# A change to a kernel

A Trainium2 kernel in raw Bass. Each change is traced through the code before it is run; then its result is given, and at the end why.

## The inputs

From the reference program:

~~~python
D_MODEL = 1024
BATCH = 1
SEQ = 512
DEPTH = 1
GLA_HEADS = 4
GLA_DK = 128
GLA_DV = 256
GLA_GATE_RANK = 16
GLA_TAU = 16.0
GLA_CHUNK = 64
NSA_HEADS = 8
NSA_GROUPS = 2
NSA_REP = NSA_HEADS // NSA_GROUPS
NSA_DH = 64
NSA_CMP_LEN = 32
NSA_CMP_STRIDE = 16
NSA_SLC_LEN = 64
NSA_N_SEL = 16
NSA_WINDOW = 512
NSA_Q_BLOCK = 128
D_FF = 2816
RMS_EPS = 1e-6
NEG = -1e30
GLA_QK_W = GLA_HEADS * GLA_DK
GLA_V_W = GLA_HEADS * GLA_DV
NSA_Q_W = NSA_HEADS * NSA_DH
NSA_KV_W = NSA_GROUPS * NSA_DH
NSA_GATE_W = NSA_HEADS * 3
IN_SPLITS = (GLA_QK_W, GLA_QK_W, GLA_V_W, GLA_V_W, GLA_GATE_RANK,
             NSA_Q_W, NSA_KV_W, NSA_KV_W, NSA_KV_W, NSA_KV_W, NSA_KV_W, NSA_KV_W,
             NSA_GATE_W, D_MODEL, D_MODEL)
IN_WIDTH = 4 * GLA_QK_W // 2 + 2 * GLA_V_W + GLA_GATE_RANK + NSA_Q_W + 6 * NSA_KV_W + NSA_GATE_W + 2 * D_MODEL
GRID_W = 64
D_MIX = D_MODEL
D_CONV = D_MIX // 2
D_ATTN = D_MIX - D_CONV
HEAD_DIM = 64
N_HEADS = D_ATTN // HEAD_DIM
CONV_WIDTH = 31
def setup_inputs(seed=0):
    out = dict(first_inputs(seed))
    for name, value in second_inputs(seed + 1).items():
        if name != "x":
            out[name + "_2"] = value
    return out
def setup_inputs(seed=0):
    import zlib
    import numpy as np
    out = dict(_drawn_inputs(seed))
    spreads = {}
    factors = {'nsa_cmp_pe_k': 8.0,
     'norm1_g_2': 8.0,
     'q_norm_g_2': 8.0,
     'k_norm_g_2': 8.0,
     'rpb_2': 8.0,
     'dw_bias_2': 20.001,
     'conv_ln_g_2': 29.197,
     'conv_ln_b_2': 31.276,
     'norm2_g_2': 5.865}
    for name, (base, spread) in spreads.items():
        noise = np.random.default_rng([zlib.crc32(name.encode()), seed]).standard_normal(out[name].shape)
        drawn = base * np.exp(spread * noise) if base else spread * noise
        out[name] = jnp.asarray(drawn.astype(out[name].dtype))
    for name, factor in factors.items():
        out[name] = (out[name] * factor).astype(out[name].dtype)
    return out
~~~

## The kernel

This version passes the check below. Parts that the changes do not touch are left out, as marked.

~~~python
import functools
from contextlib import ExitStack
import numpy as np
import concourse.bass as bass
from concourse import mybir
ALU = mybir.AluOpType
ACT = mybir.ActivationFunctionType
F32 = mybir.dt.float32
F32R = mybir.dt.float32r
I32 = mybir.dt.int32
AX = mybir.AxisListType
P = 128
S = 512
# ... lines 14 to 23 left out
NH, NG, DH = 8, 2, 64
# ... lines 25 to 27 left out
NCP = 32
# ... lines 29 to 97 left out
CT_COLS = [("ident", P), ("ones", P), ("sel", KD * NACH), ("reset", S), ("causal64", P), ("bias0", S), ("bias1", S),
           ("biasc", TT * NG * NCP), ("maskc", TT * NG * NCP)]
CT_AT, _n = {}, 0
for _name, _w in CT_COLS:
    CT_AT[_name] = (_n, _w)
    _n += _w
NCT = _n
def constants():
    c = np.zeros((P, NCT), np.float32)
    def put(name, a):
        at, w = CT_AT[name]
# ... lines 109 to 111 left out
    put("ones", np.ones((P, P)))
    put("sel", np.arange(NACH)[None, None] == 2 * np.arange(KD)[None, :, None] + (p // DH)[:, :, None])
    t = np.arange(S)[None]
    put("reset", np.broadcast_to((t % CH != 0), (P, S)))
# ... lines 116 to 121 left out
    n = np.arange(NCP)
    q = np.arange(TT)[None, :, None] * P + p[:, :, None]
    dc = (CST * n + CL - 1)[None, None] - q
    ok = (dc <= 0) & (n < NCMP)[None, None]
    put("biasc", np.stack([np.where(ok, dc, NEG) * 2.0 ** -(g * NR + 1) for g in range(NG)], 2))
    put("maskc", np.stack([ok] * NG, 2))
    return c
def grid_bias(rpb):
    out = np.full((QC, GR, 3, NH, KC, GR), NEG, np.float32)
    for pat, i in enumerate((0, 1, 3)):
        for c in range(QC):
            col = QC * i + c
            first = min(max(col - NAC // 2, 0), GW - NAC)
            k0, b0 = first - KEY_BASE[i], first - col + NAC - 1
            for r in range(GR):
                out[c, r, pat, :, k0:k0 + NAC] = rpb[:, GR - 1 - r:2 * GR - 1 - r, b0:b0 + NAC].transpose(0, 2, 1)
    return out.reshape(P, 3, NH, KC * GR)
def two_blocks_kernel(nc, A):
    with ExitStack() as ctx:
        def sb(name, shape, dt=F32, scope=ctx):
            return scope.enter_context(nc.sbuf_tensor(name, shape, dt))
        sems = {}
        def sem(name):
# ... lines 145 to 150 stand in the diff
        head_roots_ = sb("head_roots", [P, 3, 4 * TT])
        sb("to_a_row", [P, ROW - (FIRST // 4 + NCT + -(-NPV // 8) * 8 + 64) % ROW])
        xT = sb("xT", [P, KD, S])
        raw = sb("raw", [P, 2, CW])
        wH = sb("wH", [P, 2, CW], F32R)
        wL = sb("wL", [P, 2, CW], F32R)
        aH = sb("aH", [P, KD, S], F32R)
        aL = sb("aL", [P, KD, S], F32R)
        sq = sb("sq", [P, 2, S])
        tmp = sb("tmp", [P, 2, S])
        nx = sb("nx", [P, S])
        nr = sb("nr", [P, S])
        with ExitStack() as over:
            keys_too = sb("keys_too", [P, S], F32R, over)
        nt_ = sb("nt_", [P, S])
        ssum = sb("ssum", [P, S])
        sc1 = ExitStack()
        with ExitStack() as over:
            sb("under_keys", [P, MISC, S], F32, over)
            keys = sb("keys", [P, KWT + 1 - MISC, S], F32R, over)
        pj = sb("pj", [P, 35, S], F32, sc1)
        kcT = sb("kcT", [P, NCP], F32, sc1)
        vcS = sb("vcS", [NG * NCP, P], F32, sc1)
# ... lines 174 to 181 left out
        kcx = sb("kcx", [P, NG, 2 * NCP], F32R, sc1)
        with ExitStack() as early:
# ... lines 184 to 190 left out
        with ExitStack() as gla:
            bT = sb("bT", [P, GH, S], F32, gla)
            qe = sb("qe", [P, S], F32, gla)
            ke = sb("ke", [P, S], F32, gla)
            kd = sb("kd", [P, S], F32, gla)
            kdS = sb("kdS", [P, TT, P], F32, gla)
            vS = sb("vS", [P, TT, DV], F32, gla)
            attnT = sb("attnT", [P, TT, P], F32, gla)
            st = sb("st", [P, NCH - 1, DV], F32, gla)
            dec = sb("dec", [P, NCH], F32, gla)
        with ExitStack() as nsa:
            sb("bT_kept", [P, GH, S], F32, nsa)
            qst = sb("qst", [P, 2, NG, S], F32R, nsa)
            pS = sb("pS", [P, 2, NG, S], F32, nsa)
            pT = sb("pT", [P, NG, S], F32, nsa)
            scS = sb("scS", [P, TT, NG, NCP], F32, nsa)
            cmx = sb("cmx", [P, TT, NG], F32, nsa)
            nmx = sb("nmx", [P, 2, 2, NG], F32, nsa)
            rsum = sb("rsum", [P, 2, 2, NG], F32, nsa)
# ... lines 210 to 215 stand in the diff
            onL = sb("onL", [P, KD // 2, S], F32R, mrg)
        rs4 = [sq[:, 0, :], sq[:, 1, :], ssum[:], spare[:]]
        v_by_token = pj[:, GV:GV + 2 * TT, :].rearrange("p (t a) s -> p t (a s)", t=TT)
        sg = pj[:, 0:KD, :]
        sgn = pj[:, KD:2 * KD, :]
        zT = pj[:, KD:2 * KD, :]
        sc1.close()
        with ExitStack() as ffn:
            fH = sb("fH", [P, KF, S], F32R, ffn)
            fL = sb("fL", [P, KF, S], F32R, ffn)
            z2T = sb("z2T", [P, KD, S], F32, ffn)
        with ExitStack() as sc2:
            pk = sb("pk", [P, 8, S], F32, sc2)
            up_ = sb("up", [P, 4, S + 2 * HP + 2], F32, sc2)
            yT = sb("yT", [P, 4, S], F32, sc2)
            VS = sb("VS", [P, 2, TT, 2, P], F32, sc2)
            bmk = sb("bmk", [P, 3, NH, KC * GR], F32, sc2)
            p2 = sb("p2", [P, 3, 2, GR * KC], F32, sc2)
            pT2 = sb("pT2", [P, 3, S], F32, sc2)
# ... lines 235 to 249 left out
        B = [ctx.enter_context(nc.psum_tensor(f"bank{i}", [P, S], F32)) for i in range(8)]
# ... lines 251 to 254 left out
        def cst(name):
            at, w = CT_AT[name]
            return ct[:, at:at + w]
        def vec(name, i=0):
            return pv[:, PV_AT[name] + i:PV_AT[name] + i + 1]
        ident, ones = cst("ident"), cst("ones")
        biasg = [cst("bias0"), cst("bias1")]
        biasc = cst("biasc").rearrange("p (i g n) -> p i g n", g=NG, n=NCP)
        maskc = cst("maskc").rearrange("p (i g n) -> p i g n", g=NG, n=NCP)
        TANH_AT = {1: (0, 1), 3: (2, 3), 5: (4, 5), 7: (6, 7)}
        SILU_AT = {2: (0, 1), 4: (2, 3), 7: (4, 5), 8: (6, 7)}
        WINDOWS = ((), ((0, 0), (0, 2)), ((0, 1), (1, 1)), ((0, 3),), ((1, 0), (1, 2)), ((1, 3),))
        PER_R = len(WINDOWS)
        NSTEPS = [(r, j) for r in range(NR) for j in range(PER_R)]
        HEADS_OF_R = NG * sum(len(w) for w in WINDOWS)
        def windows(j):
            at, out = 0, []
            for br, i in WINDOWS[j]:
                out.append((br, i, slice(at, at + (i + 1) * P)))
# ... lines 274 to 283 left out
            if len(WINDOWS[j]) == 1:
                return gview_of(r)[:, 1 + br, i:i + 1, :]
            return gview_of(r)[:, 1 + br, i:last[1] + 1:last[1] - i, :] if last[0] == br else gview_of(r)[:, 1 + br:2 + last[0], i, :]
        def gview_of(r):
            return gates[:].rearrange("p i (g r b) -> p r b i g", g=NG, r=NR)[:, r]
        def upd_bank(c):
            half = (c // 2) % 2
            return (B[6], B[7], B[4], B[2])[2 * (c // 4) + c % 2][:, half * DV:(half + 1) * DV]
        ALPHA_BANK = (4, 5, 4, 6)
        R_UNITS = (3, 5, 8)
        M_UNITS = (4, 4, 8, 4, 6, 6)
        M_LAST = (4, 4, 8, 4, 5, 4)
        M_DRAIN = (1, 2)
        M_DONE = (1, 2, 4, 5)
        OG_ROOM = KD - sum(M_DRAIN)
        MBANK = (1, 7)
        SBANK, TBANK, OBANK = (2, 3), (0, 4), (5, 6)
        def over_slot(n):
            return keys[:, n - MISC, :]
        KX = {(0, 0, 0): over_slot(KCT), (0, 1, 0): over_slot(VCT), (0, 1, 1): over_slot(VST), (0, 0, 1): over_slot(KST),
# ... lines 304 to 309 stand in the diff
        def in1_bank(t):
            return {4: 6, 5: 7, 6: 5, 7: 4}.get(t, t % NBANK)
        def gu1_bank(t):
            return {4: 6, 5: 7, 6: 5, 7: 4}.get(t, (PH["gu1"].t0 + t) % NBANK)
        block = ctx.enter_context(nc.Block())
        @block.sync
        def _(sp):
            def load(c_slot, c_wait, block0):
                if c_wait is not None:
                    sp.wait_ge(sem("w_lo"), c_wait)
                sp.dma_start(raw[:, c_slot, :], A["w"][:, bass.ds(block0 * P, CW)])\
                    .then_inc(sem(f"w_landed{c_slot}"), 16)
            def grid_bias(n):
                sp.dma_start(bmk[:, n // 2, (n % 2) * 4:(n % 2) * 4 + 4, :], A["bias"][:, n // 2, (n % 2) * 4:(n % 2) * 4 + 4, :])\
                    .then_inc(sem("bias_landed"), 16)
            for p in PH.values():
                n4 = p.nt // 4
                if p.c0 == 0:
                    def x_tiles(kt, n):
                        sp.dma_start(xT[:, kt:kt + n, :], A["x"][kt * P:(kt + n) * P, :].rearrange("(a p) s -> p a s", p=P))\
# ... lines 330 to 337 left out
                    sp.dma_start(ct[:, 0:2 * P], A["ct"][:, 0:2 * P]).then_inc(sem("ones_landed"), 16)
# ... lines 339 to 360 left out
        def _(pool):
            def low(c_slot, n):
                pool.wait_ge(sem("w_hi"), n)
                pool.tensor_tensor(wL[:, c_slot, :], raw[:, c_slot, :], wH[:, c_slot, :].bitcast(F32),
                                   ALU.subtract).then_inc(sem("w_lo"), 1)
# ... lines 366 to 374 left out
            pool.tensor_tensor(wL[:, 0, 0:HALF], raw[:, 0, 0:HALF], wH[:, 0, 0:HALF].bitcast(F32), ALU.subtract)\
                .then_inc(sem("first_lo"), 1)
            pool.wait_ge(sem("w_hi"), 1)
            pool.tensor_tensor(wL[:, 0, HALF:CW], raw[:, 0, HALF:CW], wH[:, 0, HALF:CW].bitcast(F32), ALU.subtract)\
# ... lines 379 to 426 left out
        def _(act):
            act.dma_start(pv[:], A["pv"]).then_inc(sem("pv_landed"), 16)
            act.preload_act_table_set("natural_log_exp_and_others")
            def high(c_slot, landed, used):
# ... lines 431 to 433 left out
                act.activation(wH[:, c_slot, :], raw[:, c_slot, :], ACT.Copy).then_inc(sem("w_hi"), 1)
            def ahead(p, j, it=0, last=False):
# ... lines 436 to 442 left out
                act.activation(wH[:, s, :], raw[:, s, :], ACT.Copy).then_inc(sem("w_hi"), 1)
            def ahead_beside(p, j, it, per):
# ... lines 445 to 447 left out
                act.activation(wH[:, s, :], raw[:, s, :], ACT.Copy).then_inc(sem("w_hi"), 1)
# ... lines 449 to 487 left out
            def high_of_x(use, gain, ready=None, norm=None, beside=False, kts=range(KD)):
                for kt in kts:
                    if ready is not None:
                        act.wait_ge(sem(ready), kt + 1)
                    act.activation(aH[:, kt, :], xT[:, kt, :], ACT.Copy, scale=vec(gain, kt))\
# ... lines 493 to 497 left out
            def load_constants(part):
                a, b = ((2 * P + (NCT - 2 * P) * (part + u) // 3) for u in range(2))
                act.dma_start(ct[:, a:b], A["ct"][:, a:b]).then_inc(sem("ct_landed"), 16)
# ... lines 501 to 504 left out
            def high_of_first(kt):
                act.wait_ge(sem(f"x_landed{kt if kt < 2 else kt // 2 * 2}"), 16)
                act.activation(aH[:, kt, :], xT[:, kt, :], ACT.Copy, scale=vec("g_mix_pre", kt)).then_inc(sem("h1_hi"), 1)
# ... lines 508 to 513 left out
            act.activation(wH[:, 0, 0:HALF], raw[:, 0, 0:HALF], ACT.Copy).then_inc(sem("first_hi"), 1)
# ... lines 515 to 517 left out
            act.activation(wH[:, 0, HALF:CW], raw[:, 0, HALF:CW], ACT.Copy).then_inc(sem("w_hi"), 1)
# ... lines 519 to 557 left out
            act.activation(alpha_w[0:ALPHA_ROWS], wa2, ACT.Copy).then_inc(sem("alpha_split"), 1)
            for row in ALPHA_AT[0:2]:
                act.activation(alpha_x[row:row + 32], pj[0:32, MISC, :], ACT.Copy).then_inc(sem("alpha_split"), 1)
# ... lines 561 to 565 left out
            def high_of_keys(br):
                for g, rows in enumerate(group_rows):
                    for half in (rows, group_rows[1 - g]):
                        act.activation(KX[br, g, 0][half], KSRC[br][rows], ACT.Copy).then_inc(sem("keys_hi"), 1)
# ... lines 570 to 600 left out
            def values_of_gla(h):
                act.activation(vS[:], v_by_token[:, :, bass.ds(h * DV, DV)], ACT.Copy).then_inc(sem("gla_vS"), 1)
            def head_of_gla(h, more):
                act.wait_ge(sem("gla_kdT"), h + 1)
                act.activation(kdS[:], B[4][:].rearrange("p (t e) -> p t e", t=TT), ACT.Copy)\
# ... lines 606 to 613 left out
            def queries(r):
                for g, rows in enumerate(group_rows):
                    act.activation(qst[rows, r % 2, g, :], pj[rows, NQ + r, :], ACT.Copy, scale=DH ** -0.5 * 2.0 ** r)\
# ... lines 617 to 639 left out
                act.preload_act_table_set("exp_and_others")
            def tanh_of_r(n):
                act.wait_ge(sem("bank_free"), NBANK + PH["mgn"].t0)
                if n >= 2:
                    act.wait_ge(sem("r_silu"), n - 1)
                act.activation(tmp[:, n % 2, :], pj[:, GRR + n, :], ACT.Tanh, scale=0.5).then_inc(sem("r_tanh"), 1)
            def probabilities(r, j):
                k = r * (PER_R - 1) + j - 1
                done = maxima_before(r, j)
                for g in range(NG):
                    for u, (_, _, cols) in enumerate(windows(j)):
                        done += 1
                        act.wait_ge(sem("nsa_max"), done)
                        p = pS[:, k % 2, g, cols]
                        act.activation(p, p, ACT.Exp, scale=-1.0, bias=nmx[:, k % 2, u, g:g + 1],
                                       accum_out=rsum[:, k % 2, u, g:g + 1]).then_inc(sem("nsa_exp"), 1)
            def over_sums(r, j):
                k = r * (PER_R - 1) + j - 1
                act.wait_ge(sem("nsa_gsc"), k + 1)
                for g in range(NG):
# ... lines 660 to 665 stand in the diff
            for s, (r, j) in enumerate(NSTEPS):
                if j == 0:
                    act.wait_ge(sem("cmp_sub"), r + 1)
                    act.activation(scS[:], scS[:], ACT.Exp, scale=2.0 ** -r).then_inc(sem("cmp_exp"), 1)
                else:
                    if j - 1 in M_DONE and s != 2:
                        ahead_beside(PH["mgn"], M_DONE.index(j - 1), r, 4)
                    probabilities(r, j)
                if s == 1:
                    ahead_beside(PH["mgn"], 0, 0, 4)
                if j == 0 and r:
# ... lines 677 to 682 stand in the diff
                    tanh_of_r(n)
                if j == 2 and r:
                    heads_out(r - 1)
                if j == 3 and r < NR - 1:
                    queries(r + 1)
            act.wait_ge(sem("gla_fin"), 2 * GH)
            act.wait_ge(sem("og_room"), 1)
            for kt in range(KD):
                if kt == OG_ROOM:
                    act.wait_ge(sem("chunk_done"), PH["mgn"].c0 + 2 * KD)
                act.activation(aH[:, kt, :], pj[:, GRR + kt, :], ACT.Copy).then_inc(sem("og_hi"), 1)
            ahead_beside(PH["mgn"], 3, NR - 1, 4)
            heads_out(NR - 1)
            def gate(dst, tiles):
                act.wait_ge(sem("bank_free"), NBANK + PH["mgn"].t0 + tiles)
                act.activation(dst, dst, ACT.Sigmoid).then_inc(sem("gates_mix"), 1)
            def gate_and_split():
                gate(sgn, 2 * KD)
                act.wait_ge(sem("nsa_out"), NR)
                for kt in range(KD // 2):
                    act.activation(onH[:, kt, :], pj[:, NQ + kt, :], ACT.Copy).then_inc(sem("on_hi"), 1)
            gemm(PH["pg"], mid=(lambda: gate(sg, KD), gate_and_split))
            def high_mix(it, t):
                act.wait_ge(sem("pn_mix"), it * 4 + (t + 1))
                act.activation(aH[:, bass.ds(it * 4 + t, 1), :], B[(PH["pn"].t0 + t) % NBANK][:].unsqueeze(1), ACT.Copy)\
# ... lines 708 to 721 left out
            def swiglu(p, before, norm, by_k=False):
# ... lines 723 to 725 left out
                def high_f(it, j):
                    act.wait_ge(sem("ff_f"), it * 2 + (before + j + 1))
                    act.activation(fH[:, bass.ds(it * 2 + j, 1), :], tmp[:, j, :].unsqueeze(1), ACT.Copy)\
# ... lines 729 to 787 left out
            def head_roots_wide(pp):
                act.wait_ge(sem("qk_root"), pp + 1)
                for of in range(2):
                    act.activation(hwide[:, of].rearrange("p t (h d) -> p t h d", h=2),
                                   hroot[:, 2 * TT * of:2 * TT * (of + 1)].rearrange("p (t h) -> p t h", h=2).unsqueeze(3)
                                   .to_broadcast([P, TT, 2, DH]),
                                   ACT.Copy, scale=(DH ** -0.5, 1.0)[of]).then_inc(sem("qk_wide"), 1)
# ... lines 795 to 799 left out
            def over_sums(s):
                act.wait_ge(sem("na_rec"), s + 1)
                for hf in range(2):
                    act.activation(p2[:, s % 3, hf, :], p2[:, s % 3, hf, :], ACT.Copy, scale=rs2[:, s, hf:hf + 1])\
                        .then_inc(sem("na_p"), 1)
            def values(pp, half):
                act.wait_ge(sem("na_VT"), 2 * pp + half + 1)
                if pp >= 2:
                    act.wait_ge(sem("na_pv"), TT * (pp - 1))
                act.activation(VS[:, pp % 2, 2 * half:2 * half + 2],
                               B[6 if pp < 3 else 4][:].rearrange("p (i v d) -> p i v d", i=2, v=2), ACT.Copy).then_inc(sem("na_VS"), 1)
            def taps(u0, n):
                for u in range(u0, u0 + n):
                    act.wait_ge(sem("conv_add"), u)
                    act.activation(tmp[:, u % 2, :], up[:, 3, u:u + S], ACT.Copy, scale=pv[:, w + u:w + u + 1])\
                        .then_inc(sem("conv_mul"), 1)
            def conv_out(n):
# ... lines 817 to 819 left out
                act.activation(yT[:, TAP_CHANNELS[n], :], B[7][:], ACT.Copy).then_inc(sem("conv_out"), 1)
            def high_out(pp):
                act.wait_ge(sem("na_pv"), TT * (pp + 1))
                act.activation(rows_first(mH[:, pp, :]), columns_first(B[5][:]), ACT.Copy).then_inc(sem("na_hi"), 1)
# ... lines 824 to 873 left out
            def high_of_conv(j):
                act.wait_ge(sem("conv_silu"), j + 1)
                act.activation(aH[:, j, :], yT[:, j, :], ACT.Copy, scale=0.5).then_inc(sem("conv_hi"), 1)
# ... lines 877 to 905 left out
            def square_and_high(t):
# ... lines 907 to 909 left out
                act.activation(aH[:, (t + 4) % KD, :], xT[:, t, :], ACT.Copy, scale=vec("g_norm2", t)).then_inc(sem("h4_hi"), 1)
# ... lines 911 to 924 left out
        def _(pe):
            def tile_products(p, it, base, tiles, H, L, first=None, mid=None, turn=0, after=None, order=None, alone=None, idle=False):
                for t in range(tiles):
# ... lines 928 to 932 left out
                    for k in range(p.k):
# ... lines 934 to 941 left out
                        block_ = slice(b * P, (b + 1) * P) if order is None else slice(order[k] * P, (order[k] + 1) * P)
# ... lines 943 to 964 left out
                    if k == 0:
                        pe.wait_ge(sem("bank_free"), it * per + (NBANK + p.t0 + t - ago))
                        pe.wait_ge(sem("w_lo"), it * per + (p.c0 + t + 1))
                    hi, lo = wH[:, s, k * P:(k + 1) * P], wL[:, s, k * P:(k + 1) * P]
                    pe.matmul(bank[:], hi, aH[:, k, :], start=(k == 0), stop=False)
                    pe.matmul(bank[:], hi, aL[:, k, :], start=False, stop=False)
                    mm = pe.matmul(bank[:], lo, aH[:, k, :], start=False, stop=(k == KD - 1))
                    if k == KD - 1:
                        mm.then_inc(sem("chunk_done"), 1)
                return mm
            def token_sums(out, src, start, stop):
                for t in range(TT):
                    mm = pe.matmul(out[:, t:t + 1], src[:, t * P:(t + 1) * P], ones[:, 0:1], start=start and t == 0, stop=stop,
                                   skip_group_check=True)
                return mm
            def total_with_last(used, bank):
                pe.wait_ge(sem("sq_used"), used - 1)
                token_sums(bank, ssum, True, False).then_inc(sem("sq_used"), 1)
                pe.wait_ge(sem("sq_ready"), used)
# ... lines 984 to 990 stand in the diff
                    mm = pe.transpose(bank[:, t * P:(t + 1) * P], root[:, t:t + 1].to_broadcast([P, P]), ident)
                mm.then_inc(sem("root_spread"), 1)
            def total(used, bank):
                pe.wait_ge(sem("sq_used"), used)
                pe.matmul(bank[:], ones, ssum[:], start=True, stop=True).then_inc(sem("sum_ready"), 1)
            pe.wait_ge(sem("zeros"), 1)
            for _ in range(2):
                mm = pe.matmul(B[7][:], tmp[:, 0, 0:P], tmp[:, 0, :], start=True, stop=True, skip_group_check=True)
            mm.then_inc(sem("zeros_done"), 1)
            p = PH["in1"]
            def group(g, tiles=4, **kw):
                tile_products(p, 0, 4 * g, tiles, aH, aL, **kw)
            pe.wait_ge(sem("bank_free"), NBANK)
            for k in range(KD):
                s = k // 2 % 2
                blocks_ = [slice((k % 2 * 4 + t) * P, (k % 2 * 4 + t + 1) * P) for t in range(4)]
                pe.wait_ge(sem("h1_hi"), k + 1)
                if k == 0:
                    pe.wait_ge(sem("first_hi"), 1)
# ... lines 1010 to 1041 left out
            def values_by_token(g, ks=range(KD)):
                for k in ks:
                    q = p.c0 + 4 * g + k // 2
                    s, cols = q % 2, slice(k % 2 * S, (k % 2 + 1) * S)
                    if k % 2 == 0:
                        pe.wait_ge(sem("w_lo"), q + 1)
                    for t in range(TT):
                        if k == 0:
                            pe.wait_ge(sem("bank_free"), p.t0 + 4 * g + t + 1)
                        bank, tokens = B[(p.t0 + 4 * g + t) % NBANK], slice(t * P, (t + 1) * P)
# ... lines 1052 to 1079 left out
            for g in range(NG):
                r = slice(g * DH, (g + 1) * DH)
# ... lines 1082 to 1089 left out
            def head_of_gla(h, ago):
# ... lines 1091 to 1100 left out
                for t in range(TT):
                    c = slice(t * P, (t + 1) * P)
# ... lines 1103 to 1110 left out
                for c in range(NCH - 1):
                    r = slice((c % 2) * CH, (c % 2) * CH + CH)
# ... lines 1113 to 1117 left out
                for e in range(2):
                    ec = slice(e * P, (e + 1) * P)
                    for t in range(TT):
                        pe.matmul(B[e][:, t * P:(t + 1) * P], vS[:, t, ec], attnT[:, t, :], start=True, stop=(t == 0),
                                  skip_group_check=True)
                        for c in (2 * t, 2 * t + 1):
                            if c:
                                cc = slice(c * CH, (c + 1) * CH)
                                mm = pe.matmul(B[e][:, cc], st[:, c - 1, ec], qe[:, cc], start=False, stop=True,
                                               skip_group_check=True)
# ... lines 1128 to 1130 left out
                pe.matmul(B[6][:], ones, sq[:, 0, :], start=True, stop=True).then_inc(sem("gla_ms"), 1)
# ... lines 1132 to 1135 left out
            rows = [slice(g * DH, (g + 1) * DH) for g in range(NG)]
# ... lines 1137 to 1143 left out
            def scores(s, r, j):
# ... lines 1145 to 1151 left out
                if j == 0:
                    for g in range(NG):
                        for i in range(TT):
                            mm = pe.matmul(B[SBANK[g]][:, i * 2 * NCP:(i + 1) * 2 * NCP], qst[:, r % 2, g, i * P:(i + 1) * P],
# ... lines 1156 to 1164 left out
            def turned(r, j):
                if j == 0:
                    if r:
                        pe.wait_ge(sem("nsa_pTS"), r * T_OF_R)
                    pe.wait_ge(sem("cmp_p"), r + 1)
                    for i in range(TT):
                        mm = pe.transpose(B[TBANK[0]][0:NG * NCP, i * P:(i + 1) * P],
                                          scS[:, i, :, :].rearrange("p g n -> p (g n)"), ident)
                    mm.then_inc(sem("nsa_pT"), 1)
                    return
                k = r * (PER_R - 1) + j - 1
                pe.wait_ge(sem("nsa_pTS"), r * T_OF_R + 1 + (j - 1) * NG)
                for g in range(NG):
                    pe.wait_ge(sem("nsa_p"), heads_before(r, j) + (g + 1) * len(WINDOWS[j]))
                    for n in range(TT):
                        mm = pe.transpose(B[TBANK[g]][:, n * P:(n + 1) * P], pS[:, k % 2, g, n * P:(n + 1) * P], ident)
                    mm.then_inc(sem("nsa_pT"), 1)
            def values(r, j):
                out = B[OBANK[r % 2]]
                pe.wait_ge(sem("nsa_pTS"), r * T_OF_R + 1 + j * NG)
# ... lines 1185 to 1191 stand in the diff
                    for g in range(NG):
                        mm = pe.matmul(out[rows[g], i * P:(i + 1) * P], vv[br][:, kt, rows[g]], pT[:, g, n * P:(n + 1) * P],
                                       start=False, stop=(br == 1 and kt == i), skip_group_check=True)
                mm.then_inc(sem("nsa_pv"), 1)
            pe.wait_ge(sem("bank_free"), NBANK + PH["mgn"].t0)
            for s in range(len(NSTEPS) + 2):
                if s == 0:
                    pe.wait_ge(sem("gla_raw"), GH)
                    scores(0, 0, 0)
                    gate_products(M_UNITS[0])
                elif s < len(NSTEPS):
                    scores(s, *NSTEPS[s])
                    if s == 1:
                        pe.wait_ge(sem("gla_head"), GH + 1)
                    gate_products((M_LAST if NSTEPS[s][0] == NR - 1 else M_UNITS)[NSTEPS[s][1]])
                elif s == len(NSTEPS):
                    gate_products(M_DRAIN[0])
                if s >= 2:
                    values(*NSTEPS[s - 2])
                if 1 <= s <= len(NSTEPS):
# ... lines 1212 to 1223 left out
            for k in range(KD):
# ... lines 1225 to 1227 left out
                blocks_ = [slice((k % 2 * 4 + t) * P, (k % 2 * 4 + t + 1) * P) for t in range(4)]
# ... lines 1229 to 1252 left out
            def add_up(k):
                pe.wait_ge(sem("sq_ready"), 4 * KD + k + 1)
                pe.matmul(B[6][:], ones, sq[:, k % 2, :], start=(k == 0), stop=(k == KD - 1),
                          skip_group_check=True).then_inc(sem("sq_used" if k < KD - 1 else "sum_ready"), 1)
            def block_product(bank, s, b, H, L, start, stop):
                hi, lo = wH[:, s, b * P:(b + 1) * P], wL[:, s, b * P:(b + 1) * P]
                pe.matmul(bank[:], hi, H, start=start, stop=False, skip_group_check=True)
                pe.matmul(bank[:], hi, L, start=False, stop=False, skip_group_check=True)
                return pe.matmul(bank[:], lo, H, start=False, stop=stop, skip_group_check=True)
            def head_sums(pp):
# ... lines 1263 to 1265 left out
                for of in range(2):
                    for t in range(TT):
                        c = 2 * (of * TT + t)
                        mm = pe.matmul(B[6][:, c:c + 2], sq[:, of, t * P:(t + 1) * P], cst("sel")[:, 0:2], start=True, stop=True,
                                       skip_group_check=True)
# ... lines 1271 to 1283 left out
            def value_turns(pp, half):
                bank = B[6 if pp < 3 else 4]
                if half == 0:
# ... lines 1287 to 1292 left out
                for i in (2 * half, 2 * half + 1):
# ... lines 1294 to 1298 left out
            heads = [slice(hf * DH, (hf + 1) * DH) for hf in range(2)]
            def scores(s, between=None, second=3):
# ... lines 1301 to 1304 left out
                for hf in range(2):
                    out = B[2][:, hf * GR * KC:(hf + 1) * GR * KC] if between else B[(2, second)[hf]][:, 0:GR * KC]
                    pe.matmul(out, pk[heads[hf], slot_of("q", pp), i * P:(i + 1) * P],
                              pk[heads[hf], slot_of("k", pp), KEY_BASE[i] * GR:(KEY_BASE[i] + KC) * GR],
                              start=True, stop=True, skip_group_check=True).then_inc(sem("na_s"), 1)
# ... lines 1310 to 1324 left out
            def values(s):
# ... lines 1326 to 1330 left out
                for v in range(2):
                    for hf in range(2):
                        n = 2 * hf + v
                        mm = pe.matmul(B[5][heads[hf], i * P:(i + 1) * P], VS[:, pp % 2, i, v, heads[hf]],
                                       pT2[:, s % 3, n * P:(n + 1) * P], start=(v == 0), stop=(v == 1), skip_group_check=True)
# ... lines 1336 to 1340 left out
            for k in range(KD):
                b = slice(k * P, (k + 1) * P)
                pe.wait_ge(sem("h3_hi"), k + 1)
                pe.matmul(bank0[:], wH[:, s0, b], aH[:, k, :], start=(k == 0), stop=False, skip_group_check=True)
                pe.matmul(bank0[:], wL[:, s0, b], aH[:, k, :], start=False, stop=False, skip_group_check=True)
                add_up(k)
            def low_products(ks):
                for k in ks:
                    pe.wait_ge(sem("h3_lo"), k + 1)
                    mm = pe.matmul(bank0[:], wH[:, s0, k * P:(k + 1) * P], aL[:, k, :], start=False, stop=(k == KD - 1), skip_group_check=True)
                return mm
            def high_products(k):
                b = slice(k * P, (k + 1) * P)
                pe.matmul(bank1[:], wH[:, s1, b], aH[:, k, :], start=(k == 0), stop=False, skip_group_check=True)
                pe.matmul(bank1[:], wL[:, s1, b], aH[:, k, :], start=False, stop=False, skip_group_check=True)
# ... lines 1356 to 1361 left out
            for k in range(KD):
                if k >= 2:
                    high_products(k)
                mm = pe.matmul(bank1[:], wH[:, s1, k * P:(k + 1) * P], aL[:, k, :], start=False, stop=(k == KD - 1), skip_group_check=True)
            mm.then_inc(sem("chunk_done"), 1)
            for t in range(2, NT2):
# ... lines 1368 to 1370 left out
                for k in range(KD):
# ... lines 1372 to 1380 left out
                    if k == 4 and t == NT2 - 1:
                        pe.wait_ge(sem("ln_add"), 3)
                        pe.wait_ge(sem("conv_out"), 3)
                        pe.matmul(B[7][:], ones, ssum[:], start=True, stop=True).then_inc(sem("sum_ready"), 1)
# ... lines 1385 to 1463 left out
        def _(dve):
# ... lines 1465 to 1498 left out
            def low_of_x(use, gain, kt):
                dve.wait_ge(sem(use + "_hi"), kt + 1)
                dve.scalar_tensor_tensor(aL[:, kt, :], xT[:, kt, :], vec(gain, kt), aH[:, kt, :].bitcast(F32),
                                         ALU.mult, ALU.subtract).then_inc(sem(use + "_lo"), 1)
            def low_of(use, src, kts):
                for kt in kts:
                    dve.wait_ge(sem(use + "_hi"), kt + 1)
                    dve.tensor_tensor(aL[:, kt, :], src(kt), aH[:, kt, :].bitcast(F32), ALU.subtract)\
# ... lines 1507 to 1530 left out
            def low_of_first(kt):
                dve.wait_ge(sem("h1_hi"), kt + 1)
                dve.scalar_tensor_tensor(aL[:, kt, :], xT[:, kt, :], vec("g_mix_pre", kt), aH[:, kt, :].bitcast(F32),
                                         ALU.mult, ALU.subtract).then_inc(sem("h1_lo"), 1)
# ... lines 1535 to 1579 left out
            dve.tensor_tensor(alpha_w[row:row + 32], wa2[row:row + 32], alpha_w[row:row + 32].bitcast(F32), ALU.subtract)\
                .then_inc(sem("alpha_split"), 1)
            dve.tensor_tensor(alpha_x[ALPHA_AT[2]:ALPHA_ROWS], pj[0:32, MISC, :], alpha_x[0:32].bitcast(F32), ALU.subtract)\
# ... lines 1583 to 1590 left out
            def log_gate(h):
                dve.wait_ge(sem("la_act"), 3 * h + 3)
                link(dve.tensor_scalar(bT[:, h, :], B[ALPHA_BANK[h]][:], vec("b_alpha", h), 0.0, ALU.add, ALU.min))
                link(dve.tensor_tensor(bT[:, h, :], bT[:, h, :], tmp[:, h % 2, :], ALU.subtract))
                dve.tensor_tensor_scan(bT[:, h, :], cst("reset"), bT[:, h, :], 0.0, ALU.mult, ALU.add)\
# ... lines 1596 to 1600 left out
            def low_of_keys(br):
                for g in (1, 0):
# ... lines 1603 to 1606 left out
                    for half in (other, rows):
                        dve.tensor_tensor(KX[br, g, 1][half], KSRC[br][rows], KX[br, g, 0][rows].bitcast(F32), ALU.subtract)\
                            .then_inc(sem("keys_lo"), 1)
                        if g == 0 and half is other:
# ... lines 1611 to 1613 left out
            link(dve.memset(vcS[:], 0.0))
            dve.wait_ge(sem("cmp_kv"), 1)
            dve.tensor_copy(kcT[:, 0:NCMP], B[6][:, 0:NCMP]).then_inc(sem("cmp_out"), 1)
            for g in range(NG):
                dve.tensor_copy(vcS[g * NCP:g * NCP + NCMP, g * DH:(g + 1) * DH], B[(7, 5)[g]][0:NCMP, 0:DH])\
                    .then_inc(sem("cmp_out"), 1)
            dve.wait_ge(sem("cmp_out"), 1)
            for g, rows in enumerate(group_rows):
                for half in (rows, group_rows[1 - g]):
                    dve.tensor_copy(kcx[half, g, 0:NCP], kcT[rows, :]).then_inc(sem("keys_c"), 1)
                dve.wait_ge(sem("keys_c"), 4 * g + 2)
                for half in (rows, group_rows[1 - g]):
                    dve.tensor_tensor(kcx[half, g, NCP:], kcT[rows, :], kcx[rows, g, 0:NCP].bitcast(F32), ALU.subtract)\
# ... lines 1627 to 1633 left out
            def differences(h):
                bh = bT[:, bass.ds(h, 1), :].rearrange("p o (n c) -> p (o n) c", c=CH)
                dve.tensor_tensor(kd[:].rearrange("p (n c) -> p n c", c=CH),
                                  bh[:, :, CH - 1:CH].to_broadcast([P, NCH, CH]), bh, ALU.subtract)\
# ... lines 1638 to 1661 left out
            def low_of_queries(r):
                for g, rows in enumerate(group_rows):
                    dve.wait_ge(sem("nsa_qhi"), r * NG + g + 1)
                    dve.scalar_tensor_tensor(qst[group_rows[1 - g], r % 2, g, :], pj[rows, NQ + r, :], DH ** -0.5 * 2.0 ** r,
                                             qst[rows, r % 2, g, :].bitcast(F32), ALU.mult, ALU.subtract).then_inc(sem("nsa_qlo"), 1)
# ... lines 1667 to 1700 left out
            with dve.Fori(0, GH - 1) as h:
                head_of_gla(h, True)
            head_of_gla(GH - 1, False)
            dve.wait_ge(sem("gla_head"), GH + 1)
            dve.wait_ge(sem("gates_ready"), 1)
            gview = gates[:].rearrange("p i (g r b) -> p r b i g", g=NG, r=NR)
            gcmp = gates[:].rearrange("p i (g r b) -> p b i g r", g=NG, r=NR)[:, 0]
            dve.tensor_tensor(gcmp, gcmp, maskc[:, :, :, 0:1].to_broadcast([P, TT, NG, NR]), ALU.mult).then_inc(sem("gates_valid"), 1)
            def compressed(r):
                for g in range(NG):
                    dve.wait_ge(sem("nsa_s"), r * PER_R * NG + g + 1)
                    if r:
                        dve.wait_ge(sem("nsa_pT"), (r - 1) * T_OF_R + 1)
                    parts = B[SBANK[g]][:, 0:TT * 2 * NCP].rearrange("p (i a n) -> p a i n", a=2, n=NCP)
                    dve.tensor_tensor(scS[:, :, g, :], parts[:, 0], biasc[:, :, g, :], ALU.add).then_inc(sem("cmp_half"), 1)
                    dve.wait_ge(sem("cmp_half"), r * NG + g + 1)
                    dve.tensor_tensor(scS[:, :, g, :], parts[:, 1], scS[:, :, g, :], ALU.add).then_inc(sem("nsa_max"), 1)
                dve.wait_ge(sem("nsa_max"), maxima_before(r, 1))
                dve.tensor_reduce(cmx[:], scS[:], AX.X, ALU.max).then_inc(sem("cmp_dve"), 1)
# ... lines 1720 to 1725 stand in the diff
                dve.wait_ge(sem("cmp_dve"), r * 4 + 2)
                dve.reciprocal(csum[:], csum[:]).then_inc(sem("cmp_dve"), 1)
                dve.wait_ge(sem("cmp_dve"), r * 4 + 3)
                dve.wait_ge(sem("gates_valid"), 1)
                dve.tensor_tensor(cgsc[:], csum[:], gview[:, r, 0], ALU.mult).then_inc(sem("cmp_dve"), 1)
                dve.wait_ge(sem("cmp_dve"), r * 4 + 4)
                dve.tensor_tensor(scS[:], scS[:], cgsc[:].unsqueeze(3).to_broadcast([P, TT, NG, NCP]), ALU.mult)\
                    .then_inc(sem("cmp_p"), 1)
            def masked_max(r, j):
                k = r * (PER_R - 1) + j - 1
                if k >= 2:
                    dve.wait_ge(sem("nsa_pT"), (k - 2) // (PER_R - 1) * T_OF_R + 1 + ((k - 2) % (PER_R - 1) + 1) * NG)
                for g in range(NG):
                    dve.wait_ge(sem("nsa_s"), (r * PER_R + j) * NG + g + 1)
                    for u, (_, i, cols) in enumerate(windows(j)):
                        dve.tensor_tensor_reduce(out=pS[:, k % 2, g, cols], in0=B[SBANK[g]][:, cols], in1=biasg[g][:, S - (i + 1) * P:S],
                                                 scale=-2.0 ** -r, scalar=3e38, op0=ALU.add, op1=ALU.min,
                                                 accum_out=nmx[:, k % 2, u, g:g + 1]).then_inc(sem("nsa_max"), 1)
            def gate_over_sum(r, j):
                k = r * (PER_R - 1) + j - 1
                nw = len(WINDOWS[j])
                dve.wait_ge(sem("nsa_exp"), heads_before(r, j) + NG * nw)
                dve.reciprocal(gsc[:, k % 2, 0:nw], rsum[:, k % 2, 0:nw]).then_inc(sem("nsa_rec"), 1)
                dve.wait_ge(sem("nsa_rec"), k + 1)
                dve.tensor_tensor(gsc[:, k % 2, 0:nw], gsc[:, k % 2, 0:nw], gates_of(r, j), ALU.mult).then_inc(sem("nsa_gsc"), 1)
            def copied(r, j):
# ... lines 1752 to 1759 stand in the diff
                    dve.tensor_copy(pT[:, g, :], B[TBANK[g]][:]).then_inc(sem("nsa_pTS"), 1)
            def gate_out(r, t):
                if r * 4 + t == KD:
                    dve.wait_ge(sem("gla_fin"), 2 * GH)
                beside(PH["mgn"], r, 4, t, B[MBANK[t % 2]], 0)
            for s, (r, j) in enumerate(NSTEPS):
                if j == 0:
                    compressed(r)
                    if r:
                        gate_out(r - 1, 3)
                else:
# ... lines 1771 to 1782 stand in the diff
                    dve.wait_ge(sem("r_tanh"), n + 1)
                    dve.scalar_tensor_tensor(pj[:, GRR + n, :], tmp[:, n % 2, :], 1.0, pj[:, GRR + n, :], ALU.add, ALU.mult)\
                        .then_inc(sem("r_silu"), 1)
            copied(*NSTEPS[-1])
            dve.wait_ge(sem("gla_fin"), 2 * GH)
            low_of("og", lambda kt: pj[:, GRR + kt, :], range(KD))
            gate_out(NR - 1, 3)
            dve.wait_ge(sem("gates_mix"), 1)
            def times_gate(it, t, bank):
                s_ = sg[:, bass.ds(it * 4 + t, 1), :]
                dve.tensor_tensor(s_, bank[:], s_, ALU.mult).then_inc(sem("bank_free"), 1)
            evict(PH["pg"], times_gate, 0, 1)
            for kt in range(KD // 2):
                dve.wait_ge(sem("on_hi"), kt + 1)
                dve.tensor_tensor(onL[:, kt, :], pj[:, NQ + kt, :], onH[:, kt, :].bitcast(F32), ALU.subtract)\
                    .then_inc(sem("on_lo"), 1)
            evict(PH["pg"], times_gate, 1, 2)
            dve.wait_ge(sem("gates_mix"), 2)
            def mix_bank(t):
# ... lines 1802 to 1808 left out
            def low_of_mix(t):
                dve.wait_ge(sem("mix1_hi"), t + 1)
                dve.tensor_tensor(aL[:, t, :], mix_bank(t), aH[:, t, :].bitcast(F32), ALU.subtract).then_inc(sem("bank_free"), 1)
# ... lines 1812 to 1835 left out
            def swiglu_pair(p, before, it, j, gate_bank, up_bank, gate_done, up_done):
# ... lines 1837 to 1847 left out
                dve.tensor_tensor(fL[:, bass.ds(it * 2 + j, 1), :], tmp[:, j, :].unsqueeze(1),
                                  fH[:, bass.ds(it * 2 + j, 1), :].bitcast(F32), ALU.subtract)\
# ... lines 1850 to 1923 left out
            def copied(s):
                dve.wait_ge(sem("na_pT"), s + 1)
                if s >= 3:
                    dve.wait_ge(sem("na_pv"), s - 2)
                dve.tensor_copy(pT2[:, s % 3, :], B[4][:]).then_inc(sem("na_pTS"), 1)
# ... lines 1929 to 1941 left out
            def low_out(pp):
                dve.wait_ge(sem("na_hi"), pp + 1)
                dve.tensor_tensor(rows_first(mL[:, pp, :]), columns_first(B[5][:]), rows_first(mH[:, pp, :].bitcast(F32)),
                                  ALU.subtract).then_inc(sem("na_lo"), 1)
            for t in range(1, NT2):
# ... lines 1947 to 1964 left out
                if t - 1 in STEP_AT:
                    copied(STEP_AT[t - 1])
# ... lines 1967 to 1999 left out
            copied(9)
# ... lines 2001 to 2014 left out
            def low_of_conv(j):
                dve.wait_ge(sem("conv_hi"), j + 1)
                dve.scalar_tensor_tensor(aL[:, j, :], yT[:, j, :], 0.5, aH[:, j, :].bitcast(F32), ALU.mult, ALU.subtract)\
# ... lines 2018 to 2021 left out
            copied(10)
# ... lines 2023 to 2027 left out
            copied(11)
# ... lines 2029 to 2039 left out
            copied(12)
# ... lines 2041 to 2043 left out
            copied(13)
            over_sums(14)
            masked_max(15)
            copied(14)
            over_sums(15)
            copied(15)
# ... lines 2050 to 2058 left out
            def low_of_out(t):
                dve.wait_ge(sem("h4_hi"), t + 1)
                a = (t + 4) % KD
                dve.scalar_tensor_tensor(aL[:, a, :], xT[:, t, :], vec("g_norm2", t), aH[:, a, :].bitcast(F32),
                                         ALU.mult, ALU.subtract).then_inc(sem("h4_lo"), 1)
# ... lines 2064 to 2082 left out
def lay_out(inputs):
# ... lines 2084 to 2133 left out
    out = {"x": f["x"].T, "w": stream, "pv": pvec, "ct": constants(), "wa2": alpha,
# ... lines 2135 to 2150 left out
~~~

## The check

Each version is built for the chip and then run in the instruction-level simulator with its race detector on. The run must end, and the outputs must be finite and agree with the reference within bounds. A version can fail by a data race, a semaphore race, a deadlock, NaN or inf, wrong values, a read of memory that it has not written, or a refusal by the build. The simulator fills memory that was never written with NaN and refuses most reads of bytes that still belong to an earlier tile. The race detector takes semaphore waits and drains, with what follows from them, as order. Queue order serves between TensorE's matmuls and transposes, except in the row-tile case below; on another engine it does not order a compute instruction's write after an earlier compute instruction's read, whatever the distance. It also counts as data races, when nothing orders them, two engines on one PSUM bank and 32-partition quadrant, reads included; two matmuls from different row tiles of one tiling mode into one bank and quadrant; and two Pool instructions in which different Q7 cores both read or both write the same 16 partitions, the cores being counted from each operand's start partition. A wait on an engine's compute instruction covers its earlier compute instructions. Most reads of SBUF or PSUM bytes last written under another tensor's name are refused, padding included.

## Change 1, to the kernel above

~~~diff
--- before.py
+++ after.py
@@ -145,6 +145,10 @@
             if name not in sems:
                 sems[name] = ctx.enter_context(nc.semaphore(name))
             return sems[name]
+        with ExitStack() as over:
+            sb("under_reset", [P, CT_AT["reset"][0]], F32, over)
+            pcx = sb("pcx", [P, S], F32R, over)
+            vch = sb("vch", [P, P], F32R, over)
         ct = sb("ct", [P, NCT])
         pv = sb("pv", [P, NPV])
         roots = sb("roots", [P, 3, TT])
@@ -210,6 +214,7 @@
             gsc = sb("gsc", [P, 2, 2, NG], F32, nsa)
             csum = sb("csum", [P, TT, NG], F32, nsa)
             cgsc = sb("cgsc", [P, TT, NG], F32, nsa)
+            vcl = sb("vcl", [P, P], F32R, nsa)
         with ExitStack() as mrg:
             sb("to_a_row_too", [P, 448], F32, mrg)
             onH = sb("onH", [P, KD // 2, S], F32R, mrg)
@@ -304,6 +309,7 @@
               (1, 0, 0): over_slot(VWT), (1, 1, 0): keys_too[:], (1, 1, 1): over_slot(MISC), (1, 0, 1): over_slot(KWT)}
         KSRC = (pj[:, KST, :], pj[:, KWT, :])
         group_rows = [slice(g * DH, (g + 1) * DH) for g in range(NG)]
+        cmp_rows = [slice(a * NG * NCP, (a + 1) * NG * NCP) for a in range(2)]
         P_OF_R = (PER_R - 1) * NG
         T_OF_R = P_OF_R + 1
         HALF = CW // 2
@@ -660,6 +666,11 @@
                     for u, (_, _, cols) in enumerate(windows(j)):
                         p = pS[:, k % 2, g, cols]
                         act.activation(p, p, ACT.Copy, scale=gsc[:, k % 2, u, g:g + 1]).then_inc(sem("nsa_p"), 1)
+            def high_of_compressed(r):
+                act.wait_ge(sem("nsa_pT"), r * T_OF_R + 1)
+                if r:
+                    act.wait_ge(sem("nsa_pv"), (r - 1) * PER_R + 1)
+                act.activation(pcx[cmp_rows[0]], B[TBANK[0]][cmp_rows[0], :], ACT.Copy).then_inc(sem("cmp_hi"), 1)
             def heads_out(r):
                 act.wait_ge(sem("nsa_pv"), (r + 1) * PER_R)
                 act.activation(pj[:, NQ + r, :], B[OBANK[r % 2]][:], ACT.Copy).then_inc(sem("nsa_out"), 1)
@@ -677,6 +688,8 @@
                     ahead_beside(PH["mgn"], 3, r - 1, 4)
                 if j:
                     over_sums(r, j)
+                if j == 1:
+                    high_of_compressed(r)
                 if (r, j) == (0, 0):
                     root_of_heads()
                 for n in TANH_AT.get(s, ()):
@@ -984,7 +997,7 @@
                 token_sums(bank, sq[:, (used - 1) % 2, :], False, True).then_inc(sem("sum_ready"), 1)
             def idle_products(n):
                 for _ in range(n):
-                    pe.matmul(B[7][:], ones, ct[:, 0:S], start=True, stop=True, skip_group_check=True)
+                    pe.matmul(B[7][:], ones, biasg[0], start=True, stop=True, skip_group_check=True)
             def spread_root(n, bank):
                 pe.wait_ge(sem("root_ready"), n)
                 for t in range(TT):
@@ -1185,7 +1198,9 @@
                 if j == 0:
                     if r >= 2:
                         pe.wait_ge(sem("nsa_out"), r - 1)
-                    pe.matmul(out[:], vcS[:], pT[0:NG * NCP, 0, :], start=True, stop=False,
+                    pe.wait_ge(sem("vc_split"), 3)
+                    pe.matmul(out[:], vch[:], pcx[:], start=True, stop=False, skip_group_check=True)
+                    pe.matmul(out[:], vcl[cmp_rows[0]], pcx[cmp_rows[0]], start=False, stop=False,
                               skip_group_check=True).then_inc(sem("nsa_pv"), 1)
                     return
                 for n, (br, i, kt) in enumerate(key_blocks(j)):
@@ -1720,6 +1735,11 @@
                 dve.wait_ge(sem("cmp_dve"), r * 4 + 1)
                 dve.tensor_tensor(scS[:], scS[:], cmx[:].unsqueeze(3).to_broadcast([P, TT, NG, NCP]), ALU.subtract)\
                     .then_inc(sem("cmp_sub"), 1)
+            def split_of_values():
+                for half in cmp_rows:
+                    dve.tensor_copy(vch[half], vcS[:]).then_inc(sem("vc_split"), 1)
+                dve.wait_ge(sem("vc_split"), 1)
+                dve.tensor_tensor(vcl[cmp_rows[0]], vcS[:], vch[cmp_rows[0]].bitcast(F32), ALU.subtract).then_inc(sem("vc_split"), 1)
             def compressed_over_sums(r):
                 dve.wait_ge(sem("cmp_exp"), r + 1)
                 dve.tensor_reduce(csum[:], scS[:], AX.X, ALU.add).then_inc(sem("cmp_dve"), 1)
@@ -1752,8 +1772,9 @@
                 if r + j:
                     dve.wait_ge(sem("nsa_pv"), r * PER_R + j)
                 if j == 0:
-                    dve.wait_ge(sem("nsa_pT"), r * T_OF_R + 1)
-                    dve.tensor_copy(pT[0:NG * NCP, 0, :], B[TBANK[0]][0:NG * NCP, :]).then_inc(sem("nsa_pTS"), 1)
+                    dve.wait_ge(sem("cmp_hi"), r + 1)
+                    dve.tensor_tensor(pcx[cmp_rows[1]], B[TBANK[0]][cmp_rows[0], :], pcx[cmp_rows[0]].bitcast(F32), ALU.subtract)\
+                        .then_inc(sem("nsa_pTS"), 1)
                     return
                 for g in range(NG):
                     dve.wait_ge(sem("nsa_pT"), r * T_OF_R + 1 + (j - 1) * NG + g + 1)
@@ -1771,12 +1792,16 @@
                     masked_max(r, j)
                 if j - 1 in M_DONE:
                     gate_out(r, M_DONE.index(j - 1))
-                if s:
+                if s and j != 1:
                     copied(*NSTEPS[s - 1])
                 if j == 0:
                     compressed_over_sums(r)
                 else:
                     gate_over_sum(r, j)
+                if s == 1:
+                    split_of_values()
+                if j == 1:
+                    copied(r, 0)
                 if j == 4 and r < NR - 1:
                     low_of_queries(r + 1)
                 for n in SILU_AT.get(s, ()):
~~~

### Trace

1. The hunks in order.
 - Allocation: `pcx` [128,512] and `vch` [128,128], both F32R, are placed under `ct` from column `CT_AT["reset"][0]`.
 - `vcl` [128,128] is appended to scope `nsa`.
 - `cmp_rows` = partitions 0:64 and 64:128.
 - ACT: `high_of_compressed(r)` reads B[0], writes `pcx[0:64]`, increments `cmp_hi`; it is called at j == 1.
 - PE: `idle_products` reads `biasg[0]` in place of `ct[:, 0:S]`. `values(r, 0)` waits `vc_split` 3 and issues two matmuls.
 - DVE: `split_of_values` at s == 1. `copied(r, 0)` writes `pcx[64:128]` and moves behind `gate_over_sum(r, 1)`.

2. Does the overlay hit a live constant? `CT_COLS` runs ident, ones, sel, reset (512), causal64 (128), bias0. The filler has 128+128+KD·NACH words, a multiple of 8, so `pcx` lies exactly on reset and `vch` exactly on causal64. Ident, ones, sel, the biases and the masks are untouched. The printed reader of reset is the scan in `log_gate`, before the NSA steps. The readers of causal64 are not printed; its name and place put it in the GLA heads.

3. Are those old reads ordered before the new writes? ACT first writes `pcx[0:64]` after `nsa_pT` >= 1. PE reached that transpose after `cmp_p` >= 1 from DVE, and that wait covers DVE's earlier scans. DVE writes `vch` at s == 1, after waiting `nsa_s`, posted by PE after the GLA products that consumed `attnT`. A queue-order-only write after read on DVE would be a race; the PE round trip supplies the order.

4. The old idle operand `ct[:, 0:S]` spans part of reset, and would be refused once those bytes belong to `pcx`. The new operand is bias0, [128,512]. Its values are at worst near 1e30, and a sum of 128 stays near 1.3e32, finite, with `start=True` into B[7]. Has bias0 landed? Columns from 2P come in three DMAs on the one semaphore `ct_landed`. The old operand already ran past 2P into the first part; bias0 lies mostly or wholly in the second. The calls and the waits on `ct_landed` are left out. A sound wait over DMAs in flight together on one semaphore is for the full count, here 48, as the Trainium skill's page "DMA: Bandwidth & Descriptors" states that an intermediate value does not tell which bytes have landed. No fault is shown.

5. Who writes `vcS` before the split? `memset` (linked), then three copies with `cmp_out`. DVE later waits `keys_c`, an increment of its own from after those copies, so all are covered. In the split, copy 1 fills `vch[0:64]` (count 1), copy 2 fills `vch[64:128]` (2), the wait for 1 covers copy 1, and the subtraction gives `vcl[0:64]` (3). All increments come from DVE in queue order, so 1 means copy 1. Both SBUF inputs of the subtraction start in quadrant 0, so the quadrant hang does not arise.

6. Values by algebra: `vch` holds V_hi twice and `pcx` holds P_hi above P_lo, so the K=128 product is V_hi·P_hi + V_hi·P_lo. The second matmul adds V_lo·P_hi with K=64. Only V_lo·P_lo is dropped, as in the kernel's other three-product splits. Unused compressed rows of `vcS` are zero. `start=True` is on the first matmul only and spans all 512 columns and 128 partitions; the second accumulates. The full-array product and the 64-row one are not two row tiles of one tiling mode.

7. Counts, NG=2, PER_R=6, T_OF_R=11. For r=0: PE step 1 runs `turned(0,0)`, `nsa_pT`=1. ACT at s=1 waits 1, writes, `cmp_hi`=1. DVE waits `cmp_hi` 1, writes `pcx[64:128]`, `nsa_pTS`=1. PE step 2 `values(0,0)` waits `nsa_pTS` 1 and `vc_split` 3, then `nsa_pv`=1. For r=1: ACT waits `nsa_pT` 12 and `nsa_pv` 1, so the r=0 reads of `pcx` are over. DVE waits `nsa_pv` 6 and `cmp_hi` 2. For r=3: `nsa_pT` 34, `nsa_pv` 13, `cmp_hi` 4, then `nsa_pTS` 34. The second matmul alone carries the `nsa_pv` increment, so one per step remains.

8. Can the moved copy close a cycle? DVE at (r,1): `masked_max`, then `gate_over_sum`, which needs `nsa_exp` from ACT's `probabilities(r,1)`, which needs only `nsa_max`. ACT's `over_sums(r,1)` needs `nsa_gsc`, issued before the copy. ACT then needs `nsa_pT` from PE step (r,1), whose `values(r-1,5)` needs `nsa_pTS` 11r. That came from `copied(r-1,5)` at DVE step (r,0). The order of `nsa_pTS` is unchanged, since `copied(r,1)` still runs at (r,2). At s=7, `tanh_of_r(6)` waits `r_silu` 5, which DVE posts after `copied(1,0)`; ACT posts `cmp_hi` before that tanh. No cycle appears. For gate tiles, PE reuses a bank freed at (r,0), (r,2), (r,3) or (r,5), on either side of the move.

9. Bank B[0]: ACT reads quadrants 0 and 1, then DVE reads after `cmp_hi`. PE's next write there, `turned(r,1)`, waits `nsa_pTS` 11r+1, behind both. The dropped direct wait on `nsa_pT` is implied by `cmp_hi`. The page "PSUM — Partial Sum Buffer" of the Trainium skill counts two readers in one bank and quadrant as a collision; the wait keeps them apart.

10. Legality and space: the DVE subtraction has one PSUM and one SBUF input with output at partition 64; the matmul operands are all F32R and written as such. `pT` is no longer read for j=0. `vcl` begins near word 7472 of `nsa`, past the end of the GLA tensors (7432); the 4544 printed words of `mrg` stop short of it. Growth is 512 bytes; the total cannot be formed from the printed lines.

11. Forecast: a pass. The riskiest new access is ACT's rewrite of `pcx[0:64]` while PE may still read it, closed by `act.wait_ge(sem("nsa_pv"), (r - 1) * PER_R + 1)`. What remains open is the unprinted placing of `idle_products` and the space headroom.

Verdict before the run: it passes the check (chance of passing: 83 in 100).

### Result

The version passed the check.

## Why change 1 passed

A near version read memory that it had not written, or went out of bounds:

~~~text
RuntimeError: Attempt to read data for sbuf tensor ct (id: 9) accessed memory that's potentially conflicting with
  - pcx (line 142, 
~~~

From that version to this one:

~~~diff
--- before.py
+++ after.py
@@ -998,5 +998,5 @@
             def idle_products(n):
                 for _ in range(n):
-                    pe.matmul(B[7][:], ones, ct[:, 0:S], start=True, stop=True, skip_group_check=True)
+                    pe.matmul(B[7][:], ones, biasg[0], start=True, stop=True, skip_group_check=True)
             def spread_root(n, bank):
                 pe.wait_ge(sem("root_ready"), n)
~~~

The easiest place to break was the reuse of `ct` bytes. `sb("under_reset", [P, CT_AT["reset"][0]], F32, over)` puts `pcx` on the reset columns and `vch` on causal64.

From `CT_COLS`, `ident`, `ones` and `sel` precede reset. The message shows that the old idle operand `ct[:, 0:S]` reached bytes of `pcx`: "Attempt to read data for sbuf tensor ct". The only line that differs gives `biasg[0]`, the column range `bias0`, which begins after both reset and causal64. Its other operand, `ones`, lies before reset. The task's rule decides this: most reads of bytes last written under another tensor's name are refused, and the message shows that this one was.

The rewriting of `pcx` each round also holds. ACT waits `nsa_pT` at `r * T_OF_R + 1` and, for later rounds, `nsa_pv` at `(r - 1) * PER_R + 1`, the increment on the second compressed matmul. DVE waits `cmp_hi` before reading `pcx[cmp_rows[0]]` and the shared PSUM bank, and PE waits `nsa_pTS` before it multiplies. `vc_split` 3 covers both copies and the remainder.

The sum keeps V_hi·P_hi, V_hi·P_lo and V_lo·P_hi. Only the small V_lo·P_lo term is dropped.

On a chip. No chip run of this version is shown, and a pass in the simulator leaves that open.

The trace in hindsight. The forecast was right. Step 4 decided it: it found that the old idle operand "would be refused once those bytes belong to `pcx`", as the near version's message shows. Steps 2 and 3 rest in part on left-out lines, the readers of causal64, and step 4 on the left-out calls and `ct_landed` waits. The pass settles, for the simulator, those reads, the landing of bias0 and the space that step 10 could not total. Recounted: T_OF_R is 11, the waits at r=3 are 34, 13 and 4, `vcl` starts at word 7472 against a GLA end of 7432, and `mrg` has 4544 words. Step 5 is false in one count: of the three copies with `cmp_out`, the first writes `kcT`, so only two write `vcS`; its conclusion stands, since DVE's wait on `keys_c` covers all three.

To carry over. When a new tensor is laid over columns of a constant table, check every slice of that table that can be read after the new writes, warm-up or idle operands included, since a wide slice from column 0 can run into the reused columns.
